# A change to a kernel

A Trainium2 kernel in raw Bass. Each change is traced through the code before it is run; then its result is given, and at the end why.

## The inputs

From the reference program:

~~~python
D_MODEL = 2048
BATCH = 1
SEQ = 256
DEPTH = 1
D_MIX = D_MODEL
SB_HEAD_DIM = 64
SB_WIDTH = D_MIX // 4
SB_HEADS = SB_WIDTH // SB_HEAD_DIM
SSM_WIDTH = D_MIX // 4
SSM_GROUP_CH = 16
SSM_GROUPS = SSM_WIDTH // SSM_GROUP_CH
SSM_STATE = 64
DIFF_WIDTH = D_MIX - SB_WIDTH - SSM_WIDTH
DIFF_HEAD_DIM = 64
DIFF_V_DIM = 2 * DIFF_HEAD_DIM
DIFF_HEADS = DIFF_WIDTH // DIFF_V_DIM
IN_COLS = 3 * SB_WIDTH + SSM_WIDTH + 3 * DIFF_WIDTH
N_GROUPS = 4
EXPERTS_PER_GROUP = 8
N_EXPERTS = N_GROUPS * EXPERTS_PER_GROUP
TOP_K_IN_GROUP = 2
D_EXPERT = D_MODEL // 4
Q_BLOCK = 128
EPS = 1e-6
kernel_name = 'hybrid_sb_s5_diffattn_hmoe'
~~~

The reference program's inputs, by name, type and shape:

~~~text
x: float32 [1, 256, 2048]
norm_mix_g: float32 [1, 2048]
w_in: float32 [1, 2048, 5120]
sb_norm_g: float32 [1, 512]
ssm_lam_re: float32 [1, 32, 64]
ssm_lam_im: float32 [1, 32, 64]
ssm_b_re: float32 [1, 32, 64, 16]
ssm_b_im: float32 [1, 32, 64, 16]
ssm_c_re: float32 [1, 32, 16, 64]
ssm_c_im: float32 [1, 32, 16, 64]
ssm_d: float32 [1, 32, 16]
ssm_log_dt: float32 [1, 32]
ssm_w_glu: float32 [1, 512, 512]
ssm_b_glu: float32 [1, 512]
ssm_norm_g: float32 [1, 512]
diff_lq1: float32 [1, 64]
diff_lk1: float32 [1, 64]
diff_lq2: float32 [1, 64]
diff_lk2: float32 [1, 64]
diff_subln_g: float32 [1, 128]
w_out: float32 [1, 2048, 2048]
norm_ffn_g: float32 [1, 2048]
router_group_w: float32 [1, 2048, 4]
router_group_b: float32 [1, 4]
router_expert_w: float32 [1, 4, 2048, 8]
router_expert_b: float32 [1, 4, 8]
expert_w1: float32 [1, 32, 2048, 512]
expert_w3: float32 [1, 32, 2048, 512]
expert_w2: float32 [1, 32, 512, 2048]
final_norm_g: float32 [2048]
~~~

## The kernel

This version passes the check below. Parts that the changes do not touch are left out, as marked.

~~~python
import concourse.bass as bass
from concourse import mybir
from contextlib import ExitStack
import math
D = 2048
T = 256
P = 128
TB = T // P
DC = D // P
SBW = D // 4
SBH = SBW // 64
SSW = D // 4
SG, SN, SC = SSW // 16, 64, 16
ST = SG * SN // P
DFH = (D - SBW - SSW) // 128
IN_COLS = 3 * SBW + SSW + 3 * (D - SBW - SSW)
NG, EPG = 4, 8
NE = NG * EPG
DE = D // 4
EC = DE // P
EPS = 1e-6
# ... lines 22 to 24 left out
UW = 4096
# ... lines 26 to 37 left out
BLOCKS = ([("u", 0, 3 * SBW)] + [("sbq", 0, 0), ("sbk", 0, SBW), ("sbv", 0, 2 * SBW)]
          + [(k, i, 3 * SBW + SSW + o * (D - SBW - SSW) + 512 * i)
             for i in range(2) for o, k in enumerate(("dfq", "dfk", "dfv"))])
NB = len(BLOCKS)
OUT_UNITS = [[(8 * half + c, o) for c in range(8)] for o, half in ((0, 0), (1, 0))]
OUT_UNITS += [[(8 + c, o) for c in range(4) for o in (0, 1)], [(c, 2) for c in range(8)],
              [(12 + c, o) for c in range(4) for o in (0, 1)]]
OUT_UNITS += [[(8 * half + c, o) for c in range(8)] for o, half in ((2, 1), (3, 0), (3, 1))]
UNITS_A = 2 * NB + len(OUT_UNITS)
ROWS = 8 * UNITS_A
BUFS = 4
def rows_done(part):
    return 2 * (part + 1)
def rows_out(n):
    return 8 * (2 * NB + n)
# ... lines 53 to 60 stand in the diff
P_DF = P_SBN + 2
P_DFN = P_DF + 14
def build(nc, x, norm_mix_g, w_in, sb_norm_g, lam_re, lam_im, b_re, b_im, c_re, c_im, ssm_d, log_dt,
          w_glu, b_glu, ssm_norm_g, lq1, lk1, lq2, lk2, subln_g, w_out, norm_ffn_g,
          rg_w, rg_b, re_w, re_b, e_w1, e_w3, e_w2, final_g, out):
    F = mybir.dt.float32
# ... lines 67 to 73 left out
    with ctx:
        def sb(name, shape, dt=F):
            return ctx.enter_context(nc.sbuf_tensor(name, shape, dt))
        def sem(name):
            return ctx.enter_context(nc.semaphore(name))
# ... lines 79 to 81 left out
        reg_x = sb("reg_x", [P, TB * D])
        reg_t_at = -(-nc.sbuf_base // 32) * 32
        reg_t = sb("reg_t", [P, DC * T])
        reg_y_at = -(-nc.sbuf_base // 32) * 32
        reg_y = sb("reg_y", [P, DC * T])
        R = mybir.dt.float32r
        act_hi = nc.alloc_sbuf_tensor_at("act_hi", [P, DC, T], R, offset=reg_t_at)
        act_x = ring4[:, 2 * UW:3 * UW].rearrange("p (c t) -> p c t", t=T)
        act_lo = nc.alloc_sbuf_tensor_at("act_lo", [P, DC, T], R, offset=ring4_at + 4 * 2 * UW)
# ... lines 91 to 97 left out
        y_hi_t = nc.alloc_sbuf_tensor_at("y_hi_t", [P, D], R, offset=reg_t_at)
        y_lo_t = nc.alloc_sbuf_tensor_at("y_lo_t", [P, D], R, offset=reg_t_at + 4 * 2048)
        h_hi = nc.alloc_sbuf_tensor_at("h_hi", [P, TB, DC, P], R, offset=reg_d_at)
        h_lo = nc.alloc_sbuf_tensor_at("h_lo", [P, TB, DC, P], R, offset=reg_d_at + 4 * 4096)
# ... lines 102 to 109 left out
        def unit(s):
            return slot(s).rearrange("p (c n) -> p c n", n=512)
        def unit2(s):
            return slot(s).rearrange("p (c n) -> p c n", n=D)
        def v3(ap, b):
            return ap.rearrange("p (a b) -> p a b", b=b)
# ... lines 116 to 122 stand in the diff
        s_ab = reg_d[:, 0:2048].rearrange("p (k r j t) -> p k r j t", k=2, r=2, t=T)
        s_v = reg_d[:, 2048:3072].rearrange("p (r j t) -> p r j t", r=2, t=T)
        s_w = v3(reg_d[:, 3072:4096], 2 * T)
        s_df = reg_d[:, 4096:6144].rearrange("p (k r n) -> p k r n", k=2, r=2)
        s_s = [reg_x[:, 1024 + i * 1024:2048 + i * 1024].rearrange("p (r j t) -> p r j t", r=2, t=T) for i in range(2)]
        s_rr = [v3(reg_x[:, 3072 + i * 512:3584 + i * 512], T) for i in range(2)]
# ... lines 129 to 131 left out
        sq = v3(reg_s[:, 0:1024], T)
        sk = v3(reg_s[:, 1024:2048], T)
        sv = v3(reg_s[:, 3072:4096], 512)
        dq = v3(reg_d[:, 0:2048], T)
        dk = v3(reg_d[:, 2048:4096], T)
        dv = v3(reg_d[:, 6144:8192], 1024)
        glu_w = v3(reg_e[:, 0:2048], 512)
        glu_s = v3(reg_e[:, 2048:3072], T)
        nrm_sq = v3(reg_e[:, 3072:4096], T)
        sp_a = v3(reg_e[:, 4096:4864], 384)
        sp_e = v3(reg_e[:, 4864:5632], 384)
        sp_t = v3(reg_e[:, 5632:6400], 384)
        sb_w = v3(reg_e[:, 6400:7168], 384)
# ... lines 145 to 150 left out
        ident = sb("ident", [P, P])
        ones = sb("ones", [P, P])
# ... lines 153 to 163 left out
        prow = sb("prow", [DC, 4, P])
        pcol = sb("pcol", [P, 64])
        g_mix, g_ffn = pcol[:, 0:16], pcol[:, 16:32]
        g_sb, g_ssm, b_gl, d_sk = (pcol[:, 32 + 4 * i:36 + 4 * i] for i in range(4))
        g_df = pcol[:, 48:49]
        spar = reg_s[0:ST, 1024:1024 + 3 * P].rearrange("p (k n) -> p k n", n=P)
        sw = sb("sw", [P, 24, ST])
        scol = sw[:, 19:24, :]
        dt2 = sb("dt2", [ST, 2])
        ki = sb("ki", [P, ST], I32)
        crT = sb("crT", [P, 2, ST, 32])
        lamv = sb("lamv", [P, 4, 64])
        lam_s = sb("lam_s", [P, 8])
        rmsc = sb("rmsc", [P, 16])
        dfc = sb("dfc", [P, 2, 16])
        rw = sb("rw", [P, DC, 4 + NE])
        rbias = sb("rbias", [P, 4 + NE])
        g_rows = sb("g_rows", [P, DC])
        g_slot = lamv[:, 3, 0:2 * QG].rearrange("p (q k) -> p q k", k=2)
        rg = lamv[:, 2, 0:4 * QG].rearrange("p (b q k) -> p b q k", b=2, k=2)
        psb = [ctx.enter_context(nc.psum_tensor(f"ps{i}", [P, 512], F)) for i in range(4)]
        ps45 = ctx.enter_context(nc.psum_tensor("ps45", [P, 1024], F))
        psb += [ps45[:, 0:512], ps45[:, 512:1024]]
        psb += [ctx.enter_context(nc.psum_tensor(f"ps{i}", [P, 512], F)) for i in (6, 7)]
        pj, at = psb[0:4], psb[4:8]
        df_p0 = [at[r][:, 0:P] for r in range(2)]
        df_p1 = [at[r][:, P:3 * P] for r in range(2)]
        def out_bank(o, b):
            return (pj[b], pj[2 + b], at[2 + b], pj[b])[o]
# ... lines 193 to 199 left out
        x_in = [sem(f"x_in{i}") for i in range(2)]
        lam_in = sem("lam_in")
        par_in = sem("par_in")
# ... lines 203 to 207 left out
        gr_in = sem("gr_in")
        x2_in = sem("x2_in")
        fg_in = sem("fg_in")
        cst = sem("cst")
        b_zero = sem("b_zero")
        gchain = sem("gchain")
# ... lines 214 to 222 stand in the diff
        tr_done = sem("tr_done")
        tr_evac = sem("tr_evac")
        pT_done = sem("pT_done")
        pT_evac = sem("pT_evac")
        sp_done = sem("sp_done")
        sp_read = sem("sp_read")
        sT_done = sem("sT_done")
# ... lines 230 to 305 left out
        lg = v3(reg_s[:, 2048:2048 + 2 * 36], 36)
        sel = v3(reg_s[:, 2128:2128 + 2 * NE], NE)
        selb = reg_s[:, 2256:2256 + NE].bitcast(BF).rearrange("p (b e) -> p b e", e=NE)
        x_p = v3(reg_s[:, 2288:2288 + 2 * NE], NE)
# ... lines 310 to 314 left out
        x_sum = v3(reg_s[:, 2874:2876], 1)
        x_r = v3(reg_s[:, 2876:2880], 2)
        x_g = v3(reg_s[:, 2880:2884], 2)
# ... lines 318 to 324 left out
        x_t = v3(reg_t[:, 2048:2048 + ITEMS * NE], NE)
        r_ = lambda o, w: v3(rtmp[:, o:o + 2 * w], w)
# ... lines 327 to 331 left out
        xeT = [v3(t[:, 0:2048], QG * SLOT) for t in (reg_y, reg_s)]
        a1 = reg_y[:, 2048:2560]
        a3 = reg_y[:, 2560:3072]
        hs = reg_y[:, 3072:3328]
        hT = v3(reg_y[:, 3328:3584], SLOT)
        h_sq_t = reg_s[:, 0:2048].rearrange("p (k b n) -> p k b n", k=2, b=TB)
        def h_columns(b, k):
            return xt[:, b, 512 * k:512 * k + 512].rearrange("p (q c) -> p c q", c=DC)
        fg = slot(slot_of(0))[:, 0:D]
        junk = reg_y[:, 0:2048]
        fin = dfc[:, 0, 0:8]
# ... lines 343 to 350 left out
        def _(sp):
            for b in range(TB):
                sp.dma_start(xt[:, b, :], x_v[:, b, :]).then_inc(x_in[b], 16)
            sp.dma_start(spar[:, 0, :], lam_re.rearrange("l (j h) n -> (l j) (h n)", h=2)).then_inc(lam_in, 16)
            sp.dma_start(spar[:, 1, :], lam_im.rearrange("l (j h) n -> (l j) (h n)", h=2)).then_inc(lam_in, 16)
            sp.dma_start(dt2[:, :], log_dt.rearrange("l (j h) -> (l j) h", h=2)).then_inc(lam_in, 16)
            sp.dma_start(prow[:, 0, :], norm_mix_g.rearrange("l (c p) -> (l c) p", p=P)).then_inc(par_in, 16)
            sp.dma_start(prow[:, 1, :], norm_ffn_g.rearrange("l (c p) -> (l c) p", p=P)).then_inc(par_in, 16)
            for i, r in enumerate((sb_norm_g, ssm_norm_g, b_glu)):
                sp.dma_start(prow[4 * i:4 * i + 4, 2, :], r.rearrange("l (c p) -> (l c) p", p=P)).then_inc(par_in, 16)
            sp.dma_start(prow[12:16, 2, :], ssm_d.rearrange("l (q g) c -> (l q) (g c)", q=4)).then_inc(par_in, 16)
            sp.dma_start(prow[0:1, 3, :], subln_g).then_inc(par_in, 16)
# ... lines 363 to 376 left out
            for n in range(UNITS_A):
# ... lines 378 to 392 left out
                if n == 12:
                    sp.wait_ge(sy_used, ST)
                    for b in range(TB):
                        sp.dma_start(xt[:, b, :], x_v[:, b, :]).then_inc(x2_in, 16)
# ... lines 397 to 408 left out
            sp.dma_start(fg, final_g.unsqueeze(0).broadcast_to([P, D])).then_inc(fg_in, 16)
            for k in range(2 * TB):
                sp.wait_ge(f_out, k + 1)
                w = slice(D // 2 * (k % 2), D // 2 * (k % 2) + D // 2)
                sp.dma_start(out_v[:, k // 2, w], xt[:, k // 2, w]).then_inc(f_st, 16)
            sp.wait_ge(f_st, 16 * 2 * TB)
        @block.gpsimd
        def _(g):
# ... lines 417 to 422 left out
            link(G.memset(ident[:], 0.0))
            pick_ident = G.affine_select(out=ident[:, :], in_=ident[:, :], compare_op=ALU.not_equal, fill=1.0, base=0,
                                         pattern=[[-1, P]], channel_multiplier=1)
            pick_ident.then_inc(cst, 1)
            for t, val in ((ones, 1.0), (tri_neg, -1.0), (ones_neg, -1.0), (ident_b, 0.0), (ones_b, 1.0),
# ... lines 428 to 443 left out
            G.tensor_copy(iota_s[:, :], iota_i).then_inc(cst, 1)
# ... lines 445 to 461 left out
            def x_low(chunks):
                for c in chunks:
                    g.wait_ge(row_used, R0 - DC + X_ORDER.index(c) + 1)
                    G.tensor_tensor(act_lo[:, c, :], act_x[:, c, :], act_hi[:, c, :], ALU.subtract).then_inc(x_lo, 1)
# ... lines 466 to 477 left out
            g.wait_ge(rk_ready, 2)
            with g.Fori(1, ITEMS) as i_:
                item_landed(g.value_load(ids[0:1, ds(i_, 1)], min_val=0, max_val=NE - 1))
        @block.scalar
        def _(a):
# ... lines 483 to 498 stand in the diff
                    i = row[0]
                    u, c = i // 8, i % 8
                    if c == 0:
                        a.wait_ge(ring_in[u % SLOTS_A], 16 * (u // SLOTS_A + 1))
                    if i - R0 >= BUFS:
# ... lines 504 to 516 stand in the diff
                a.wait_ge(row_used, 16 * (n_ + 1))
                for k in range(2):
                    src = pj[2 * (n_ % 2) + k]
                    if kind == "u":
                        last = A.activation(uT[:, 2 * k:2 * k + 2, :], v3(src[:, :], T), cp)
                    elif kind in ("sbq", "dfq"):
                        q = sq if kind == "sbq" else dq
                        last = A.activation(q[:, 4 * i + 2 * k:4 * i + 2 * k + 2, :], v3(src[:, :], T), cp, scale=QSCALE)
                    elif kind in ("sbk", "dfk"):
                        kt = sk if kind == "sbk" else dk
                        last = A.activation(kt[:, 4 * i + 2 * k:4 * i + 2 * k + 2, :], v3(src[:, :], T), cp)
                    elif kind == "sbv":
                        last = A.activation(sv[:, k, :], src[:, :], cp)
                    else:
# ... lines 531 to 538 stand in the diff
            def decay(p):
                if p == 0:
                    a.wait_ge(s_decay, 1)
                    a.wait_ge(c_ready, 1)
                if p >= 2:
                    a.wait_ge(s_scan, p - 1)
                for i in range(2):
                    j = 2 * p + i
                    last = A.activation(s_rr[p % 2][:, i, 1:T], ones[:, 0:1].broadcast_to([P, T - 1]), cp, scale=scol[:, 0, j:j + 1])
                last.then_inc(s_decay, 1)
# ... lines 549 to 556 stand in the diff
            for p in range(2, 5):
                decay(p)
            evac(2)
            for p in range(5, ST // 2):
                decay(p)
            evac(3)
            highs(rows_done(Y_STEP[-1]))
            a.wait_ge(s_state, ST // 2)
# ... lines 565 to 575 left out
            A.activation(nrm_sq[:, :, :], yT[:, 4:8, :], ACT.Square).then_inc(nsq, 1)
            highs(rows_done(P_SB))
            a.wait_ge(nsum, 1)
            A.activation(rstd_t, at[2][:, 0:T], ACT.Sqrt, scale=1.0 / SSW, bias=lam_s[:, 6:7]).then_inc(nrt, 1)
            for hp in range(SBH // 2):
# ... lines 581 to 588 left out
                A.activation(sp_e[:, :, :], sp_a[:, :, :], ACT.Exp, scale=-1.0).then_inc(z_abs, 2)
# ... lines 590 to 600 left out
                A.activation(yT[:, hp, :], at[2][:, 0:T], cp).then_inc(sbo_evac, 1)
# ... lines 602 to 606 left out
            A.activation(nrm_sq[:, :, :], yT[:, 0:4, :], ACT.Square).then_inc(nsq, 1)
            highs(rows_done(P_SBN))
            a.wait_ge(nsum, 2)
            A.activation(rstd_t, at[3][:, 0:T], ACT.Sqrt, scale=1.0 / SBW, bias=lam_s[:, 6:7]).then_inc(nrt, 1)
            a.wait_ge(lam_sum, 1)
            A.activation(lam_s[:, 2:4], lam_s[:, 0:2], ACT.Exp).then_inc(lam_exp, 1)
            def df_exp(h):
                a.wait_ge(d_max, h + 1)
                nm, su = dfc[:, h % 2, 0:4], dfc[:, h % 2, 4:8]
                for r in range(2):
                    A.activation(df_p0[r], df_p0[r], ACT.Exp, bias=nm[:, r:r + 1], accum_out=su[:, r:r + 1])
                    last = A.activation(df_p1[r], df_p1[r], ACT.Exp, bias=nm[:, 2 + r:3 + r], accum_out=su[:, 2 + r:3 + r])
                last.then_inc(d_exp, 1)
            def df_copy(h):
                a.wait_ge(d_pv, h + 1)
                A.activation(yT[:, 8 + h, :], at[3][:, (h % 2) * T:(h % 2) * T + T], cp).then_inc(d_y, 1)
            def df_squares(k):
                a.wait_ge(d_y, 4 * k + 4)
                A.activation(v3(df_sq, T), yT[:, 8 + 4 * k:12 + 4 * k, :], ACT.Square).then_inc(nsq, 1)
            def df_roots(k):
                a.wait_ge(nsum, 3 + k)
                a.wait_ge(ny, 2 + k)
                for i in range(2):
                    last = A.activation(df_rt[:, 512 * i:512 * i + 512], at[i][:, :], ACT.Sqrt, scale=1.0 / P, bias=lam_s[:, 6:7])
                last.then_inc(nrt, 1)
            def y_high(k):
# ... lines 633 to 635 left out
                A.activation(act_hi[:, 4 * k:4 * k + 4, :], yT[:, 4 * k:4 * k + 4, :], cp).then_inc(y_hi, 1)
# ... lines 637 to 663 left out
            def h_squares(k):
                a.wait_ge(h_add, TB * (k + 1))
                w = slice(512 * k, 512 * k + 512)
                if k >= 2:
                    a.wait_ge(h_sq, k - 1)
                for b in range(TB):
                    last = A.activation(h_sq_t[:, k % 2, b, :], xt[:, b, w], ACT.Square, accum_out=fin[:, 4 * b + k:4 * b + k + 1])
                last.then_inc(h_sq, 1)
            def h_high(k):
                for b in range(TB):
                    A.activation(h_hi[:, b, :, 32 * k:32 * k + 32], h_columns(b, k), cp).then_inc(hp_hi, 1)
            def h_evac(n_):
                a.wait_ge(tr_done, DC // 2 + n_ + 1)
                for k in range(2):
                    c = 2 * n_ + k
                    last = A.activation(h_T[:, c, :], pj[2 + n_ % 2][:, k * T:(k + 1) * T], cp, scale=g_ffn[:, c:c + 1])
                last.then_inc(tr_evac, 1)
# ... lines 681 to 700 left out
            A.activation(ident_r[:, :], ident[:, :], cp).then_inc(id_r, 1)
            a.wait_ge(h_rs, 1)
            A.activation(rmsc[:, 4:6], rmsc[:, 2:4], ACT.Sqrt).then_inc(achain, 1)
            a.wait_ge(rt_m, 1)
            A.activation(r_ex, r_xg, ACT.Exp).then_inc(rt_e, 1)
            def a_silu(n_):
                a.wait_ge(e_hT, n_ + 1)
                a.wait_ge(e_h, n_ + 1)
                A.activation(hs, psb[2][:, 0:256], ACT.Silu).then_inc(e_silu, 1)
            def a_up(g_, n_, q):
# ... lines 711 to 713 left out
                A.activation(v3(a1, P), psb[0][:, :].rearrange("p (q f) -> p f q", f=EC), cp,
                             scale=g_slot[:, q, 0:1]).then_inc(e_a1, 1)
            def a_down(i_, n_, q):
                a.wait_ge(slot_free, used(n_, 6))
                a.wait_ge(e_comb, i_ * 8 + 1)
                for k in range(4):
                    A.activation(y_hi_t[64 * q:64 * q + 64, 512 * k:512 * k + 512],
                                 psb[3 + k // 2][64 * (k % 2):64 * (k % 2) + 64, :], cp).then_inc(e_yhi, 1)
# ... lines 722 to 735 left out
            for b in range(TB):
                if b:
                    a.wait_ge(f_sq, 1)
                for c in range(4):
                    a.wait_ge(e_acc, (extra + (ITERS - 1)) * 8 + 4 * b + c + 2)
                    w = slice(512 * c, 512 * c + 512)
                    last = A.activation(junk[:, w], xt[:, b, w], ACT.Square, accum_out=fin[:, 4 * b + c:4 * b + c + 1])
                last.then_inc(f_sq, 1)
                a.wait_ge(f_rs, 2 * b + 1)
                A.activation(rmsc[:, 4 + b:5 + b], rmsc[:, 2 + b:3 + b], ACT.Sqrt).then_inc(f_sq, 1)
        @block.vector
        def _(v):
# ... lines 748 to 754 left out
            def exp_rows(dst, src, k, f, t, kint):
# ... lines 756 to 758 left out
                link(V.tensor_scalar(k, t, MAGIC, -126.0, ALU.subtract, ALU.max))
                link(V.tensor_scalar(k, k, 127.0, None, ALU.min))
                link(V.scalar_tensor_tensor(f, k, -0.693359375, src, ALU.mult, ALU.add))
                link(V.scalar_tensor_tensor(f, k, 2.12194440054690583e-4, f, ALU.mult, ALU.add))
                link(V.tensor_scalar(t, f, 1.0 / 5040, None, ALU.mult))
                for c in (1.0 / 720, 1.0 / 120, 1.0 / 24, 1.0 / 6, 0.5, 1.0):
# ... lines 765 to 774 stand in the diff
            V.tensor_scalar(rmsc[:, 2:4], rmsc[:, 0:2], 1.0 / D, EPS, ALU.mult, ALU.add).then_inc(rstd_s, 1)
# ... lines 776 to 796 stand in the diff
            R = lambda i: sw[:, i, :]
            exp_rows(R(16), R(2), R(5), R(6), R(7), ki[:, :])
            link(V.tensor_tensor(R(2), R(0), R(16), ALU.mult))
            link(V.tensor_tensor(R(3), R(1), R(16), ALU.mult))
            c1 = 6.28125
# ... lines 802 to 853 left out
            def c_gains():
                v.wait_ge(cT_done, 2)
                fre = scol[:, 3, :].unsqueeze(2).broadcast_to([P, ST, 32])
                fim = scol[:, 4, :].unsqueeze(2).broadcast_to([P, ST, 32])
# ... lines 858 to 874 left out
            while w_ < T:
                if w_ == 64:
                    c_gains()
                pr, pi = (t.unsqueeze(2).broadcast_to([P, ST, w_]) for t in now)
                er, ei = ph[:, 0, :, 0:w_], ph[:, 1, :, 0:w_]
                if w_ < 128:
                    t1, t2, t3, t4 = (reg_d[:, 1024 * i:1024 * i + 1024].rearrange("p (j t) -> p j t", j=ST)[:, :, 0:w_] for i in range(4))
# ... lines 882 to 891 left out
                else:
                    t1 = reg_d[:, 0:2048].rearrange("p (j t) -> p j t", j=ST)
                    t2 = reg_d[:, 2048:4096].rearrange("p (j t) -> p j t", j=ST)
# ... lines 895 to 902 left out
            def s_pair(p):
                v.wait_ge(bu_done, 2 * p + 2)
                js = slice(2 * p, 2 * p + 2)
# ... lines 906 to 935 left out
            for p in range(ST // 2):
# ... lines 937 to 953 left out
            for i in range(2):
                link(V.tensor_tensor(lamv[:, 2 * i, :], lamv[:, 2 * i, :], lamv[:, 2 * i + 1, :], ALU.mult))
                last = V.reduce_sum(lam_s[:, i:i + 1], lamv[:, 2 * i, :], axis=AX)
# ... lines 957 to 966 left out
            link(V.tensor_tensor(lam_s[:, 4:5], lam_s[:, 2:3], lam_s[:, 3:4], ALU.subtract))
            link(V.tensor_scalar(lam_s[:, 5:6], lam_s[:, 4:5], LAM_INIT, None, ALU.add))
            link(V.tensor_scalar(g_df, g_df, 1.0 - LAM_INIT, None, ALU.mult))
            def df_max(h):
# ... lines 971 to 973 left out
                mx = dfc[:, h % 2, 8:12]
# ... lines 975 to 978 left out
                V.tensor_scalar(dfc[:, h % 2, 0:4], mx, -1.0, None, ALU.mult).then_inc(d_max, 1)
            def df_norm(h, n_):
                w = slice(T * (h % 4), T * (h % 4 + n_))
# ... lines 982 to 1032 left out
            for k in range(4):
                v.wait_ge(row_used, rows_out((5, 5, 6, 8)[k]))
                for b in range(TB):
                    w = slice(512 * k, 512 * k + 512)
                    V.tensor_tensor(xt[:, b, w], out_bank(k, b)[:, :], xt[:, b, w], ALU.add).then_inc(h_add, 1)
                if k:
                    h_low(k - 1)
            v.wait_ge(tr_done, DC)
# ... lines 1041 to 1043 left out
            last.then_inc(tr_evac, 1)
            v.wait_ge(h_sq, 4)
            link(V.reduce_sum(rmsc[:, 8:10], v3(fin, 4), axis=AX))
            V.tensor_scalar(rmsc[:, 2:4], rmsc[:, 8:10], 1.0 / D, EPS, ALU.mult, ALU.add).then_inc(h_rs, 1)
# ... lines 1048 to 1050 left out
            V.reciprocal(rmsc[:, 10:12], rmsc[:, 4:6]).then_inc(h_rs, 1)
# ... lines 1052 to 1088 left out
            link(V.tensor_tensor_scan(x_e, ones[:, 0:NE], x_n, 0.0, ALU.mult, ALU.add))
# ... lines 1090 to 1124 left out
            def gates():
# ... lines 1126 to 1136 left out
                rms2 = rmsc[:, 10:12].unsqueeze(2)
# ... lines 1138 to 1145 left out
            def v_gather(g_, nq, banks=BANKS):
                w = nq * SLOT
                for m in range(DC // 2):
                    v.wait_ge(e_gath, g_ * 8 + m + 1)
                    V.tensor_tensor(xeT[m // 4][:, 2 * (m % 4):2 * (m % 4) + 2, 0:w],
                                    v3(psb[banks[m % 3]][:, :], QG * SLOT)[:, :, 0:w],
                                    g_rows[:, 2 * m:2 * m + 2].unsqueeze(2).broadcast_to([P, 2, w]), ALU.mult).then_inc(e_gev, 1)
            def v_gates(g_):
                v.wait_ge(e_gs, g_ + 1)
                V.tensor_copy(lamv[:, 3, 0:2 * QG], psb[7][:, 0:2 * QG]).then_inc(e_gsev, 1)
                v.wait_ge(e_gsev, g_ + 1)
            def v_up(n_, q):
                v.wait_ge(slot_free, used(n_, 4))
                v.wait_ge(e_hT, n_ + 1)
                V.tensor_scalar(v3(a3, P), psb[1][:, :].rearrange("p (q f) -> p f q", f=EC), g_slot[:, q, 1:2], None,
                                ALU.mult).then_inc(e_a3, 1)
            def v_hidden(n_):
                v.wait_ge(e_silu, n_ + 1)
                V.tensor_tensor(hT[:, :, :], v3(psb[2][:, 256:512], SLOT), v3(hs, SLOT), ALU.mult).then_inc(e_h, 1)
            def v_down(n_, q):
                for k in range(4):
                    v.wait_ge(e_yhi, n_ * 4 + k + 1)
                    w = slice(512 * k, 512 * k + 512)
                    last = V.tensor_tensor(y_lo_t[64 * q:64 * q + 64, w], psb[3 + k // 2][64 * (k % 2):64 * (k % 2) + 64, :],
                                           y_hi_t[64 * q:64 * q + 64, w], ALU.subtract)
                last.then_inc(e_ylo, 1)
            def v_add(i_, ks):
                for k in ks:
                    b, c = k // 4, k % 4
                    v.wait_ge(e_comb, i_ * 8 + k + 2)
                    w = slice(512 * c, 512 * c + 512)
                    V.tensor_tensor(xt[:, b, w], psb[6 + k % 2][:, :], xt[:, b, w], ALU.add).then_inc(e_acc, 1)
            def v_turned(i_):
                v.wait_ge(e_st, i_ + 1)
                V.tensor_copy(selT[:, :], psb[5][:, 0:T]).then_inc(e_stev, 1)
# ... lines 1181 to 1230 left out
            for b in range(TB):
                v.wait_ge(f_sq, 2 * b + 1)
                link(V.reduce_sum(rmsc[:, 12 + b:13 + b], fin[:, 4 * b:4 * b + 4], axis=AX))
                V.tensor_scalar(rmsc[:, 2 + b:3 + b], rmsc[:, 12 + b:13 + b], 1.0 / D, EPS, ALU.mult, ALU.add).then_inc(f_rs, 1)
                v.wait_ge(f_sq, 2 * b + 2)
                V.reciprocal(rmsc[:, 6 + b:7 + b], rmsc[:, 4 + b:5 + b]).then_inc(f_rs, 1)
                v.wait_ge(f_rs, 2 * b + 2)
                for k in range(2):
                    w = slice(D // 2 * k, D // 2 * k + D // 2)
                    V.scalar_tensor_tensor(xt[:, b, w], xt[:, b, w], rmsc[:, 6 + b:7 + b], fg[:, w], ALU.mult, ALU.mult).then_inc(f_out, 1)
        @block.tensor
        def _(pe):
# ... lines 1243 to 1270 stand in the diff
                k, q = n_ // 4, n_ % 4
                TR(at[2 + n_ % 2][:, P * (n_ // 2):P * (n_ // 2) + P], bnat[:, k, 4 * q:4 * q + 4, :].rearrange("p a c -> p (a c)"), ident[:, :]).then_inc(bT_done, 1)
# ... lines 1273 to 1279 stand in the diff
                last.then_inc(cT_done, 1)
            row = [R0]
            def products(out, lhs, rhs, first, last_):
                for i, (p, q) in enumerate(((0, 0), (0, 1), (1, 0))):
                    last = M(out, lhs[p], rhs[q], start=first and i == 0, stop=last_ and i == 2, skip_group_check=True)
                return last
            def next_row():
                i = row[0]
                row[0] += 1
                pe.wait_ge(row_lo, i - R0 + 1)
                return w_hi[:, i % BUFS, :], w_lo[:, i % BUFS, :]
            def native_row(n_, cc, banks):
                u = 2 * n_ + cc // 8
# ... lines 1293 to 1299 stand in the diff
                        last = M(banks[b][:, :], act_x[:, cc, b * P:(b + 1) * P], w, start=cc == 0, stop=cc == DC - 1,
                                 skip_group_check=True)
                else:
                    for ct in range(4):
                        last = M(banks[ct // 2][:, (ct % 2) * T:(ct % 2) * T + T], w[:, ct * P:(ct + 1) * P], act_x[:, cc, :],
                                 start=cc == 0 and ct % 2 == 0, stop=cc == DC - 1, skip_group_check=True)
                return last
            def project(part):
                n_ = part // 8
                kind = BLOCKS[n_][0]
# ... lines 1310 to 1318 stand in the diff
                        native_row(n_, cc, banks).then_inc(row_used, 1)
                        continue
                    w = next_row()
                    if 16 * n_ + cc < R0 + DC:
                        pe.wait_ge(x_lo, X_ORDER.index(cc) + 1)
                    x_ = act_hi[:, cc, :], act_lo[:, cc, :]
                    if kind in ("sbv", "dfv"):
                        for b in range(TB):
                            last = products(banks[b][:, :], [t[:, b * P:(b + 1) * P] for t in x_], w, cc == 0, cc == DC - 1)
                    else:
                        for ct in range(4):
                            last = products(banks[ct // 2][:, (ct % 2) * T:(ct % 2) * T + T], [t[:, ct * P:(ct + 1) * P] for t in w], x_,
                                            cc == 0 and ct % 2 == 0, cc == DC - 1)
                    last.then_inc(row_used, 1)
            def s_in(pair):
# ... lines 1334 to 1339 left out
                for k in range(2):
                    for j in (2 * pair, 2 * pair + 1):
                        rows = slice(32 * (j % 4), 32 * (j % 4) + 32)
                        ins = M(at[j % 2][:, k * T:(k + 1) * T], bT[rows, k, j // 4, :], uT[rows, j // 4, :], start=True, stop=True)
                        if k:
                            ins.then_inc(bu_done, 1)
            def s_y(pair):
# ... lines 1347 to 1350 left out
                for k in range(2):
                    for j in (2 * pair, 2 * pair + 1):
                        i = j % 4
                        ins = M(at[2 + q % 2][32 * i:32 * i + 32, 0:T], crT[:, k, j, :], s_s[pair % 2][:, k, j % 2, :],
# ... lines 1355 to 1357 left out
            def glu():
                pe.wait_ge(glu_in, 16)
                pe.wait_ge(gelu_s, 4)
                for co in range(4):
                    for c in range(4):
                        last = M(at[co // 2][:, (co % 2) * T:(co % 2) * T + T], glu_w[:, c, co * P:(co + 1) * P], uT[:, c, :],
                                 start=c == 0, stop=c == 3)
                    last.then_inc(glu_done, 1)
            def sums4(n_, bank):
                pe.wait_ge(nsq, n_)
                for q in range(4):
                    last = M(bank[:, 0:T], ones[:, :], nrm_sq[:, q, :], start=q == 0, stop=q == 3)
                last.then_inc(nsum, 1)
            def sb_scores(hp):
# ... lines 1372 to 1376 left out
                rows = [slice(64 * k, 64 * k + 64) for k in range(2)]
                for k in range(2):
                    M(at[k][:, 0:T], sk[rows[k], hp, 0:P], sq[rows[k], hp, :], start=True, stop=True, skip_group_check=True)
                for k in range(2):
                    M(at[k][:, T:T + P], sk[rows[k], hp, P:T], sq[rows[k], hp, P:T], start=False, stop=True, skip_group_check=True)
                for k in range(2):
                    M(at[k][:, 0:P], ident_b[:, :], smask_b[:, :], start=False, stop=True, skip_group_check=True)
                    last = M(at[k][:, T:T + P], ident_b[:, :], smask_b[:, :], start=False, stop=True, skip_group_check=True)
                last.then_inc(z_done, 1)
            def sb_cum(hp):
                pe.wait_ge(z_sp, hp + 1)
                for k in range(2):
                    z = at[k]
                    M(z[:, 0:T], tri_neg[:, :], sp_t[:, k, 0:T], start=False, stop=True, skip_group_check=True)
                    M(z[:, P:T], ones_neg[:, :], sp_t[:, k, T:T + P], start=False, stop=True, skip_group_check=True)
                    last = M(z[:, T:T + P], tri_neg[:, :], sp_t[:, k, T:T + P], start=False, stop=True, skip_group_check=True)
                last.then_inc(z_cum, 1)
            def sb_out(hp):
# ... lines 1395 to 1399 left out
                for k in range(2):
                    h = 2 * hp + k
                    o = at[2][64 * k:64 * k + 64, :]
                    M(o[:, 0:T], sv[:, 0, 64 * h:64 * h + 64], sb_w[:, k, 0:T], start=True, stop=True)
                    last = M(o[:, P:T], sv[:, 1, 64 * h:64 * h + 64], sb_w[:, k, T:T + P], start=False, stop=True, skip_group_check=True)
                last.then_inc(sbo_done, 1)
            def df_scores(h):
# ... lines 1407 to 1414 left out
                rows = [slice(64 * r, 64 * r + 64) for r in range(2)]
                for r in range(2):
                    M(df_p0[r], dq[rows[r], h, 0:P], dk[rows[r], h, 0:P], start=True, stop=False, skip_group_check=True)
                for r in range(2):
                    M(df_p1[r], dq[rows[r], h, P:T], dk[rows[r], h, :], start=False, stop=False, skip_group_check=True)
                for r in range(2):
                    M(df_p0[r], ident_b[:, :], mask_b[:, 0, :], start=False, stop=True, skip_group_check=True)
                    last = M(df_p1[r][:, P:T], ident_b[:, :], mask_b[:, 1, :], start=False, stop=True, skip_group_check=True)
                last.then_inc(d_sc, 1)
            def df_tr(h):
# ... lines 1425 to 1427 left out
                for k in range(3):
                    last = TR(at[2][:, k * P:(k + 1) * P], df_a[:, k * P:(k + 1) * P], ident[:, :])
                last.then_inc(d_tr, 1)
            def df_out(h):
# ... lines 1432 to 1437 left out
                M(o, dv[:, 0, h * P:(h + 1) * P], df_aT[:, 0:T], start=True, stop=True)
                M(o[:, P:T], dv[:, 1, h * P:(h + 1) * P], df_aT[:, T:T + P], start=False, stop=True,
                  skip_group_check=True).then_inc(d_pv, 1)
            def df_sums(k):
                pe.wait_ge(nsq, 3 + k)
                pe.wait_ge(d_a, 4 * k + 4)
                for i in range(2):
# ... lines 1445 to 1450 stand in the diff
                steps[P_BT + k // 2].append((b_transpose, k))
            for k in range(ST // 2):
                steps[S_STEP[k]].append((s_in, k))
                steps[Y_STEP[k]].append((s_y, k))
            steps[P_GLU].append((glu,))
            steps[P_SB].append((sums4, 1, at[2]))
            for hp in range(SBH // 2):
                p = P_SB + 3 * hp
                steps[p].append((sb_scores, hp))
                steps[p + 2].append((sb_cum, hp))
                steps[p + 3].append((sb_out, hp))
            steps[P_SBN].append((sums4, 2, at[3]))
            for h in range(4):
                p = P_DF + 3 * h
                steps[p].append((df_scores, h))
                steps[p + 2].append((df_tr, h))
                steps[p + 3].append((df_out, h))
            steps[P_DFN].append((df_sums, 0))
            for part in range(8 * NB):
                project(part)
                for f, *args in steps[part]:
                    f(*args)
            def out_rows(n_, which=range(8)):
                for i in which:
                    cc, o = OUT_UNITS[n_][i]
                    if cc == 0:
                        pe.wait_ge(*((pj_evac, NB - 1), (pj_evac, NB), (d_y, DFH), (h_add, 2))[o])
                    w = next_row()
                    pe.wait_ge(y_lo, cc // 4 + 1)
                    if n_ >= len(OUT_UNITS) - SLOTS_A and i == 7:
                        pe.sem_inc(slot_free, 1)
                    for b in range(TB):
                        last = products(out_bank(o, b)[:, :], [t[:, cc, b * P:(b + 1) * P] for t in (act_hi, act_lo)], w,
                                        cc == 0, cc == DC - 1)
# ... lines 1485 to 1494 left out
            out_rows(2, range(2, 8))
            out_rows(3)
            pe.wait_ge(ny, 4)
            pe.sem_inc(slot_free, 2)
            def h_transpose(k):
# ... lines 1500 to 1513 stand in the diff
                    for b in range(TB):
                        last = M(at[0][:, 36 * b:36 * b + 36], h_T[:, c, b * P:(b + 1) * P], rw[:, c, :],
                                 start=c == 0 and b == 0, stop=c == DC - 1, skip_group_check=True)
                if k == 3:
                    last.then_inc(rt_done, 1)
# ... lines 1519 to 1533 left out
            def keep_clock(n_, bank, rhs):
                for _i in range(n_):
                    M(bank[:, :], ident[:, :], rhs, start=True, stop=True)
            keep_clock(4, psb[7], xt[:, 0, 0:512])
            pe.wait_ge(rt_sel, 1)
            M(at[1][:, 0:NE], before_b[:, :], selb[:, 0, :], start=True, stop=True)
            M(at[1][:, NE:2 * NE], before_b[:, :], selb[:, 1, :], start=True, stop=False)
            M(at[1][:, NE:2 * NE], ones_b[:, :], selb[:, 0, :], start=False, stop=True)
            M(at[2][:, 0:NE], ones_b[:, :], selb[:, 0, :], start=True, stop=False)
            M(at[2][:, 0:NE], ones_b[:, :], selb[:, 1, :], start=False, stop=True).then_inc(rk_done, 1)
# ... lines 1544 to 1548 left out
            def gather(g_, nq, banks=BANKS, chunks=range(DC)):
                w = nq * SLOT
                pe.wait_ge(e_sel, g_ + 1)
                for c in chunks:
                    bank, o = psb[banks[c // 2 % 3]], c % 2 * QG * SLOT
# ... lines 1554 to 1556 left out
                    for part in (h_hi, h_lo):
                        for b in range(TB):
                            last = M(bank[:, o:o + w], part[:, b, c, :], selS[:, b, 0:nq, :].rearrange("p q s -> p (q s)"),
# ... lines 1560 to 1563 left out
            def gates(g_, nq):
                pe.wait_ge(e_selw, g_ + 1)
                for q in range(nq):
                    for b in range(TB):
                        for k in range(2):
                            last = M(psb[7][64 * k:64 * k + 64, 2 * q:2 * q + 2], selS[:, b, q, :].bitcast(F), rg[:, b, q, :],
                                     start=b == 0 and q == 0, stop=b == 1, skip_group_check=True)
                last.then_inc(e_gs, 1)
            def up(n_, q, m, halves):
                for half in halves:
                    s = landed(n_, 2 * m + half)
                    for c in range(8):
                        cc = 8 * half + c
                        i = c % 2
                        last = M(psb[m][64 * i:64 * i + 64, :], xeT[half][:, c, 64 * q:64 * q + 64], unit(s)[:, c, :],
                                 start=cc < 2, stop=cc >= DC - 2)
                    last.then_inc(slot_free, 1)
            def turn(n_):
                for m, (ready, src) in enumerate(((e_a1, a1), (e_a3, a3))):
                    pe.wait_ge(ready, n_ + 1)
                    for f in range(EC):
                        last = M(psb[2][:, 256 * m + 64 * f:256 * m + 64 * f + 64], src[:, f * P:(f + 1) * P], stack2[:, :],
                                 start=True, stop=True)
                last.then_inc(e_hT, 1)
            def down(n_):
                pe.wait_ge(e_h, n_ + 2)
                for half in range(2):
                    s = landed(n_, 4 + half)
                    for f in range(2):
                        for i in range(4):
                            last = M(psb[3 + i // 2][64 * (i % 2):64 * (i % 2) + 64, :], hT[:, 2 * half + f, :],
                                     unit2(s)[:, f, 512 * i:512 * i + 512],
                                     start=half == 0 and f == 0, stop=half == 1 and f == 1)
                    last.then_inc(slot_free, 1)
            def combine(i_, ks):
                for k in ks:
                    b, c = k // 4, k % 4
                    w = slice(512 * c, 512 * c + 512)
                    if k >= 2:
                        pe.wait_ge(e_acc, i_ * 8 + k)
                    M(psb[6 + k % 2][:, :], selT[:, b * P:b * P + P], y_hi_t[:, w], start=True, stop=False)
                    M(psb[6 + k % 2][:, :], selT[:, b * P:b * P + P], y_lo_t[:, w], start=False, stop=True).then_inc(e_comb, 1)
            def slots_to_rows(i_, h):
                for b in range(TB):
                    last = M(psb[5][:, b * P:b * P + P], selS[:, b, QE * h:QE * h + QE, :].rearrange("p q s -> p (q s)"),
# ... lines 1609 to 1650 left out
            keep_clock(4, psb[7], xt[:, 0, 0:512])
            pe.wait_ge(hp_lo, 4 * TB)
            pe.wait_ge(id_r, 1)
            gather(0, QG, BANKS_0, range(0, DC // 2))
            pe.wait_ge(e_gev, 4)
            up(0, 0, 0, (0,))
            gather(0, QG, BANKS_0, range(DC // 2, DC))
# ... lines 1658 to 1669 left out
            keep_clock(4, psb[0], unit2(slot_of(5))[:, 0, 0:512])
# ... lines 1671 to 1678 left out
_OUTS = [((1, T, D), 'float32')]
def kernel(**inputs):
# ... lines 1681 to 1686 left out
    for name in _INS:
        a = _np.ascontiguousarray(inputs[name])
        arrays[f"in_{name}_dram"] = a
        args.append(nc.dram_tensor(f"in_{name}_dram", a.shape, _mybir.dt.from_np(a.dtype), kind="ExternalInput").ap())
    for i, (shape, dtype) in enumerate(_OUTS):
        dt = _mybir.dt.from_np(_np.dtype(dtype))
        args.append(nc.dram_tensor(f"out_{i}_dram", shape, dt, kind="ExternalOutput").ap())
# ... lines 1694 to 1697 left out
~~~

## The check

Each version is built for the chip and then run in the instruction-level simulator with its race detector on. The run must end, and the outputs must be finite and agree with the reference within bounds. A version can fail by a data race, a semaphore race, a deadlock, NaN or inf, wrong values, a read of memory that it has not written, or a refusal by the build. The simulator fills memory that was never written with NaN and refuses most reads of bytes that still belong to an earlier tile.

## Change 1, to the kernel above

~~~diff
--- before.py
+++ after.py
@@ -53,8 +53,8 @@
 R0 = 72
 X_ORDER = [(R0 + i) % DC for i in range(DC)]
 P_BT = 4
-S_STEP = [9] + [14 + 27 * k // 10 for k in range(ST // 2 - 1)]
-Y_STEP = [16 + (27 * k + 9) // 10 for k in range(ST // 2)]
+S_STEP = [9] + [15 + 27 * k // 10 for k in range(ST // 2 - 1)]
+Y_STEP = [17 + (27 * k + 9) // 10 for k in range(ST // 2)]
 P_GLU = Y_STEP[-1] + 3
 P_SB = P_GLU + 4
 P_SBN = P_SB + 3 * (SBH // 2) + 1
@@ -116,7 +116,9 @@
         xt = v3(reg_x[:, :], D)
         h_T = v3(reg_y[:, :], T)
         yT = v3(reg_y[:, :], T)
-        xn = v3(reg_y[:, :], D)
+        x_sqr = v3(reg_y[:, :], D)
+        rms_d = v3(reg_y[:, 0:2 * P], P)
+        rms_b = reg_y[:, 2 * P:2 * P + T]
         uT = yT[:, 4:8, :]
         ph = reg_e[:, :].rearrange("p (k j t) -> p k j t", k=2, t=T)
         bT = reg_x[:, 0:1024].rearrange("p (k q n) -> p k q n", k=2, n=P)
@@ -214,9 +216,11 @@
         vchain = sem("vchain")
         achain = sem("achain")
         xsum = sem("xsum")
-        xnorm_v = sem("xnorm_v")
+        eps_set = sem("eps_set")
+        rms_diag = sem("rms_diag")
+        rms_mm = sem("rms_mm")
         tr_evac_v = sem("tr_evac_v")
-        xnorm = sem("xnorm")
+        rms_row = sem("rms_row")
         rstd_s = sem("rstd_s")
         x_hi = sem("x_hi")
         x_lo = sem("x_lo")
@@ -483,16 +487,16 @@
             A = nc.scalar
             cp = ACT.Copy
             half = D // 2
+            a.wait_ge(eps_set, 1)
+            A.activation(dfc[:, 0, 0:1], lam_s[:, 6:7], ACT.Sqrt)
             a.wait_ge(x_in[0], 16)
-            A.activation(xn[:, 0, :], xt[:, 0, :], ACT.Square, accum_out=rmsc[:, 0:1]).then_inc(xsum, 1)
+            A.activation(x_sqr[:, 0, :], xt[:, 0, :], ACT.Square, accum_out=rmsc[:, 0:1]).then_inc(xsum, 1)
             a.wait_ge(x_in[1], 16)
-            A.activation(xn[:, 1, 0:half], xt[:, 1, 0:half], ACT.Square, accum_out=rmsc[:, 14:15]).then_inc(xsum, 1)
+            A.activation(x_sqr[:, 1, 0:half], xt[:, 1, 0:half], ACT.Square, accum_out=rmsc[:, 14:15]).then_inc(xsum, 1)
             a.wait_ge(rstd_s, 1)
             A.activation(rmsc[:, 4:6], rmsc[:, 2:4], ACT.Sqrt).then_inc(achain, 1)
-            a.wait_ge(rstd_s, 2)
-            for i in range(2):
-                w = slice(half * i, half * i + half)
-                A.activation(xn[:, 0, w], xt[:, 0, w], cp, scale=rmsc[:, 6:7]).then_inc(xnorm, 1)
+            a.wait_ge(rms_mm, 1)
+            A.activation(rms_b, at[3][:, T:2 * T], cp).then_inc(rms_row, 1)
             row = [R0]
             def highs(done):
                 while row[0] < min(done + BUFS, ROWS):
@@ -504,13 +508,6 @@
                         a.wait_ge(row_used, i - BUFS + 1)
                     A.activation(w_hi[:, i % BUFS, :], unit(u % SLOTS_A)[:, c, :], cp).then_inc(row_hi, 1)
                     row[0] += 1
-            a.wait_ge(pT_evac, 1)
-            for n_ in range(0, DC // 2, 2):
-                a.wait_ge(tr_done, n_ + 1)
-                for k in range(2):
-                    c = 2 * n_ + k
-                    last = A.activation(act_x[:, c, :], pj[n_ % 4][:, k * T:(k + 1) * T], cp, scale=g_mix[:, c:c + 1])
-                last.then_inc(tr_evac, 1)
             def evac(n_):
                 kind, i, _c = BLOCKS[n_]
                 highs(16 * (n_ + 1))
@@ -531,8 +528,8 @@
                         last = A.activation(dv[:, k, 512 * i:512 * i + 512], src[:, :], cp)
                 last.then_inc(pj_evac, 1)
             evac(0)
-            a.wait_ge(xnorm, 2)
-            a.wait_ge(xnorm_v, 2)
+            a.wait_ge(tr_done, DC // 2)
+            a.wait_ge(xsum, 3)
             a.wait_ge(bT_done, 8)
             for i in range(2):
                 A.activation(bT[:, :, i:4:2, :], at[2 + i][:, :].rearrange("p (k q n) -> p k q n", k=2, n=P), cp).then_inc(bT_evac, 1)
@@ -549,8 +546,7 @@
             decay(0)
             decay(1)
             evac(1)
-            a.wait_ge(tr_evac_v, DC // 4)
-            a.wait_ge(tr_evac, DC // 4)
+            a.wait_ge(tr_evac_v, DC)
             for k in range(4):
                 last = A.activation(act_hi[:, 4 * k:4 * k + 4, :], act_x[:, 4 * k:4 * k + 4, :], cp)
             last.then_inc(x_hi, 1)
@@ -765,10 +761,10 @@
                     link(V.scalar_tensor_tensor(t, t, c, f, ALU.add, ALU.mult))
                 link(V.tensor_scalar(kint, k, 127.0, 2.0 ** 23, ALU.add, ALU.mult))
                 link(V.scalar_tensor_tensor(dst, t, 1.0, kint.bitcast(F), ALU.add, ALU.mult))
-            V.memset(lam_s[:, 6:7], EPS)
+            V.memset(lam_s[:, 6:7], EPS).then_inc(eps_set, 1)
             v.wait_ge(x_in[1], 16)
             half = D // 2
-            V.scalar_tensor_tensor(xn[:, 1, half:], xt[:, 1, half:], 1.0, xt[:, 1, half:], ALU.mult, ALU.mult,
+            V.scalar_tensor_tensor(x_sqr[:, 1, half:], xt[:, 1, half:], 1.0, xt[:, 1, half:], ALU.mult, ALU.mult,
                                    accum_out=rmsc[:, 15:16]).then_inc(xsum, 1)
             v.wait_ge(xsum, 3)
             link(V.tensor_tensor(rmsc[:, 1:2], rmsc[:, 14:15], rmsc[:, 15:16], ALU.add))
@@ -776,21 +772,21 @@
             v.wait_ge(achain, 1)
             V.reciprocal(rmsc[:, 6:8], rmsc[:, 4:6]).then_inc(rstd_s, 1)
             v.wait_ge(rstd_s, 2)
-            for i in range(2):
-                w = slice(half * i, half * i + half)
-                V.tensor_scalar(xn[:, 1, w], xt[:, 1, w], rmsc[:, 7:8], None, ALU.mult).then_inc(xnorm_v, 1)
+            v.wait_ge(cst, 1)
+            for b in range(TB):
+                last = V.tensor_scalar(rms_d[:, b, :], ident[:, :], rmsc[:, 6 + b:7 + b], None, ALU.mult)
+            last.then_inc(rms_diag, 1)
             v.wait_ge(lam_in, 16 * 3)
             V.tensor_copy(spar[:, 2, :].rearrange("p (h n) -> p h n", h=2),
                           dt2[:, :].unsqueeze(2).broadcast_to([ST, 2, 64])).then_inc(sp_done, 1)
             v.wait_ge(pT_done, 1)
-            V.tensor_copy(pcol[:, 0:49], at[0][:, 0:49]).then_inc(pT_evac, 1)
+            V.tensor_copy(pcol[:, 0:49], at[3][:, 0:49]).then_inc(pT_evac, 1)
             v.wait_ge(pT_evac, 1)
-            for n_ in range(1, DC // 2, 2):
-                v.wait_ge(tr_done, n_ + 1)
-                for k in range(2):
-                    c = 2 * n_ + k
-                    last = V.tensor_scalar(act_x[:, c, :], pj[n_ % 4][:, k * T:(k + 1) * T], g_mix[:, c:c + 1], None, ALU.mult)
-                last.then_inc(tr_evac_v, 1)
+            v.wait_ge(rms_row, 1)
+            for c in range(DC):
+                v.wait_ge(tr_done, c // 2 + 1)
+                V.scalar_tensor_tensor(act_x[:, c, :], psb[c // 2][:, (c % 2) * T:(c % 2) * T + T], g_mix[:, c:c + 1], rms_b,
+                                       ALU.mult, ALU.mult).then_inc(tr_evac_v, 1)
             v.wait_ge(sT_done, 1)
             V.tensor_copy(sw[:, 0:3, :], at[1][:, 0:3 * ST].rearrange("p (k j) -> p k j", j=ST)).then_inc(sp_read, 1)
             v.wait_ge(sp_read, 1)
@@ -1243,28 +1239,36 @@
             M = nc.tensor.matmul
             TR = nc.tensor.transpose
             pe.wait_ge(cst, 1)
-            for m in range(DC // 2):
-                if m % 4 == 0:
-                    pe.wait_ge(xnorm, m // 4 + 1)
-                    pe.wait_ge(xnorm_v, m // 4 + 1)
-                if m >= 4:
-                    pe.wait_ge(tr_evac if m % 2 == 0 else tr_evac_v, (m - 4) // 2 + 1)
+            def x_transposes(m, b):
                 for k2 in range(2):
-                    for b in range(TB):
-                        c = 2 * m + k2
-                        last = TR(pj[m % 4][:, k2 * T + b * P:k2 * T + b * P + P], xn[:, b, c * P:(c + 1) * P], ident[:, :])
-                last.then_inc(tr_done, 1)
-                if m == 1:
-                    pe.wait_ge(par_in, 16 * 7)
-                    for i in range(3):
-                        TR(at[0][:, 16 * i:16 * i + 16], prow[:, i, :], ident[0:16, 0:16])
-                    TR(at[0][:, 48:49], prow[0:1, 3, :], ident[0:1, 0:1]).then_inc(pT_done, 1)
-                if m == 3:
-                    pe.wait_ge(sp_done, 1)
-                    for i in range(3):
-                        last = TR(at[1][:, 16 * i:16 * i + 16], spar[:, i, :], ident[0:16, 0:16])
-                    last.then_inc(sT_done, 1)
-            pe.wait_ge(cst, 2)
+                    c = 2 * m + k2
+                    last = TR(psb[m][:, k2 * T + b * P:k2 * T + b * P + P], xt[:, b, c * P:(c + 1) * P], ident[:, :])
+                return last
+            last_m = DC // 2 - 1
+            pe.wait_ge(x_in[0], 16)
+            for m in range(last_m):
+                x_transposes(m, 0)
+            pe.wait_ge(par_in, 16 * 7)
+            for i in range(3):
+                TR(at[3][:, 16 * i:16 * i + 16], prow[:, i, :], ident[0:16, 0:16])
+            TR(at[3][:, 48:49], prow[0:1, 3, :], ident[0:1, 0:1]).then_inc(pT_done, 1)
+            pe.wait_ge(x_in[1], 16)
+            for m in range(last_m):
+                x_transposes(m, 1).then_inc(tr_done, 1)
+                if m == 2:
+                    pe.wait_ge(cst, 2)
+                    pe.wait_ge(rms_diag, 1)
+                    M(at[3][:, T:2 * T], ones[:, :], rms_d.rearrange("p b t -> p (b t)"), start=True, stop=True).then_inc(rms_mm, 1)
+            pe.wait_ge(pT_evac, 1)
+            pe.wait_ge(rms_row, 1)
+            x_transposes(last_m, 0)
+            x_transposes(last_m, 1).then_inc(tr_done, 1)
+            def s_transpose():
+                pe.wait_ge(tr_evac_v, 12)
+                pe.wait_ge(sp_done, 1)
+                for i in range(3):
+                    last = TR(at[1][:, 16 * i:16 * i + 16], spar[:, i, :], ident[0:16, 0:16])
+                last.then_inc(sT_done, 1)
             def b_transpose(n_):
                 if n_ == 0:
                     pe.wait_ge(b_in, 16 * 4)
@@ -1273,7 +1277,7 @@
             def c_transpose(k):
                 if k == 0:
                     pe.wait_ge(c_in, 16 * 4)
-                    pe.wait_ge(pT_evac, 1)
+                    pe.wait_ge(tr_evac_v, DC)
                     pe.wait_ge(sp_read, 1)
                 for q in range(4):
                     last = TR(at[k][:, P * q:P * q + P], (cnat, cnat2)[k][:, q, :, :].rearrange("p d n -> p (d n)"), ident[:, :])
@@ -1293,7 +1297,7 @@
                 if cc % 8 == 0:
                     pe.wait_ge(ring_in[u % SLOTS_A], 16 * (u // SLOTS_A + 1))
                 if n_ == 0:
-                    pe.wait_ge(tr_evac if cc // 2 % 2 == 0 else tr_evac_v, cc // 4 + 1)
+                    pe.wait_ge(tr_evac_v, max(cc + 1, 4))
                 w = unit(u % SLOTS_A)[:, cc % 8, :]
                 if BLOCKS[n_][0] == "sbv":
                     for b in range(TB):
@@ -1310,9 +1314,6 @@
                 if part % 8 == 0:
                     if n_ >= 2:
                         pe.wait_ge(pj_evac, n_ - 1)
-                    elif n_ == 0:
-                        pe.wait_ge(tr_evac, 3)
-                        pe.wait_ge(tr_evac_v, 3)
                 banks = pj[2 * (n_ % 2):2 * (n_ % 2) + 2]
                 for cc in (2 * (part % 8), 2 * (part % 8) + 1):
                     if 16 * n_ + cc < R0:
@@ -1445,6 +1446,7 @@
                     last = M(at[i][:, :], ones[:, :], df_sq[:, 512 * i:512 * i + 512], start=True, stop=True)
                 last.then_inc(nsum, 1)
             steps = [[] for _i in range(8 * NB)]
+            steps[0].append((s_transpose,))
             for k in range(2):
                 steps[3 + k].append((c_transpose, k))
             for k in range(8):
@@ -1500,14 +1502,14 @@
                 pe.wait_ge(h_add, TB * (k + 1))
                 for m in (2 * k, 2 * k + 1):
                     if m >= 2:
-                        pe.wait_ge(tr_evac, DC // 4 + m - 1)
+                        pe.wait_ge(tr_evac, m - 1)
                     for k2 in range(2):
                         for b in range(TB):
                             c = 2 * m + k2
                             last = TR(pj[2 + m % 2][:, k2 * T + b * P:k2 * T + b * P + P], xt[:, b, c * P:(c + 1) * P], ident[:, :])
                     last.then_inc(tr_done, 1)
             def h_logits(k):
-                pe.wait_ge(tr_evac, DC // 4 + 2 * k + 2)
+                pe.wait_ge(tr_evac, 2 * k + 2)
                 if k == 0:
                     pe.wait_ge(rw_in, 16 * 7)
                 for c in range(4 * k, 4 * k + 4):
~~~

### Trace

1. The hunks in order.
 - Constants: `S_STEP` entries after the first and all of `Y_STEP` move one step later. `P_GLU` and later steps follow.
 - Views: `xn` becomes `x_sqr`. `rms_d` (reg_y columns 0:256) and `rms_b` (256:512) are new.
 - Semaphores: `xnorm` and `xnorm_v` go. `eps_set`, `rms_diag`, `rms_mm` and `rms_row` come.
 - Scalar: an early Sqrt into `dfc`. The scaling of x goes, and a copy of `at[3][:, T:2 * T]` to `rms_b` comes. Its half of the `act_x` evacuation goes.
 - Scalar waits: the `bT` evacuation waits `tr_done` 8 and `xsum` 3. The high parts wait `tr_evac_v` 16.
 - Vector: the memset increments `eps_set`. `rms_d` is diag(1/rms). `pcol` is read from `at[3]`. All 16 chunks are evacuated by Vector.
 - Tensor: raw x is transposed into `psb[0..7]`. The parameter transposes and the row-sum matmul use `at[3]`. `s_transpose` moves to step 0. Waits in `c_transpose`, `native_row`, `project`, `h_transpose` and `h_logits` change.

2. Steps. ST is 16, so `S_STEP` = 9, 15, 17, 20, 23, 25, 28, 31 and `Y_STEP` = 17, 20, 23, 26, 28, 31, 34, 36. `P_GLU` is 39, `P_SB` 43, `P_SBN` 56, `P_DF` 58 and `P_DFN` 72. NB is 10, so `steps` has 80 entries and the last index, 72, is in range.
 Does an evacuation now deadlock? `decay(4)` waits `s_scan` 3, which needs `s_in(2)` at step 17. PE needs `evac(1)`, issued before it, only at part 24. `decay(7)` waits `s_scan` 6, pair 5, step 25, and PE stops for `evac(2)` only at part 32; `evac(2)` precedes `decay(5)`. No cycle shows in the printed lines. The exact places of `evac(4)` and later are left out.

3. reg_y writes. `x_sqr` covers all 4096 columns: Scalar writes 0:3072 and Vector 3072:4096. Vector writes `rms_d` only after `xsum` 3 and `rstd_s` 2, so the Scalar squares have completed. Scalar writes `rms_b` after `rms_mm`, which follows `rms_diag`. `uT` is columns 1024:2048, disjoint from `rms_d` and `rms_b`. All these views have writers before their reads.

4. Early Sqrt. `lam_s[:, 6:7]` is written by the memset and read after `eps_set` 1. The `dfc` column is overwritten by `df_max` much later, behind chains that run through Scalar. Closed.

5. Release of reg_x. `bT` overlays xt columns 0:1024. Readers of xt are the PE transposes, the Scalar squares and the Vector square. `tr_done` receives 7 increments in the loop and one from `x_transposes(last_m, 1)`, total 8 = `DC // 2`. `xsum` 3 covers the squares. Closed. `h_evac` waits `DC // 2 + n_ + 1`, so the offset of 8 also remains right.

6. Counts of `tr_evac`. The old Scalar loop ran for n_ = 0, 2, 4, 6 and gave 4 = `DC // 4`. That loop is gone and the h waits drop `DC // 4`: for m = 2 the wait is 1, and for k = 3 it is 8. Consistent.

7. Banks in the first projection. Chunk c sits in `psb[c // 2]`. `native_row` for n_ = 0 writes `pj[0]` and `pj[1]`, holding chunks 0 to 3, and waits `max(cc + 1, 4)`. That covers both bank release and the operand `act_x[:, cc]`. For cc = 15 the wait is 16. `s_transpose` writes `at[1]` = psb5, holding chunks 10 and 11, and waits 12. `c_transpose` waits 16 before `at[0]`, and it runs at step 3, before `b_transpose` at step 4 writes `at[2]` and `at[3]`. Closed.

8. Deadlock in the preamble. PE: `pT_done`, transposes m = 0, 1, 2, wait `rms_diag`, matmul, `rms_mm`, m = 3 to 6, wait `pT_evac` and `rms_row`, m = 7. Scalar needs `rms_mm` for `rms_row`. Vector gives `rms_diag` before waiting `pT_done`, then waits `rms_row`. Each wait is met by an earlier instruction. The lines ahead of the second `cst` increment are partly left out, and PE already waited for 2 before. No cycle.

9. Values. Multiplying `ones` by diag(1/rms) broadcasts the row of 1/rms over all partitions. `act_x` = xT × g × rms_b, the same normalisation up to rounding. The matmul's `start=True` clears bits, not data, in psb7, so the 49 parameter columns survive. Values are right.

10. Bank psb7 (`at[3]`), before the last transposes. Three engines use it. PE writes columns 0:49 and raises `pT_done`. Vector reads them: `V.tensor_copy(pcol[:, 0:49], at[3][:, 0:49]).then_inc(pT_evac, 1)`. PE also issues `M(at[3][:, T:2 * T], ones[:, :], ...)`. Scalar then reads `at[3][:, T:2 * T]`.
 What orders the matmul against Vector's read? The matmul waits `cst` 2 and `rms_diag` 1. `rms_diag` is raised before the copy, so it puts nothing after the copy. `pe.wait_ge(pT_evac, 1)` stands after the loop, too late. From the other side the copy waits only `lam_in` and `pT_done`; `pT_done` precedes the matmul on PE. Vector's `rms_row` wait comes after the copy. So nothing orders the two accesses.
 Columns are disjoint, but both are in one 2 KiB bank over all four quadrants. The Trainium skill's PSUM page says two engines on the same bank and quadrant at once collide, disjoint columns included, with no hardware arbitration.

11. Could timing separate them? PE most likely reaches m == 2 early, because 1/rms needs squares, a Sqrt and a reciprocal after x lands. It then sits on `rms_diag`. When Vector raises it, PE starts a 256-column fp32 matmul while Vector performs one short copy into `spar` and then reads psb7, since `pT_done` and `lam_in` are probably met. The windows are close and may well overlap. The Scalar read of columns 256:512 has no order against Vector's read either: it waits only `rms_mm`. That is a second pair on the same bank.

12. Other accesses of psb7. `x_transposes(7, 0)` waits `pT_evac` and `rms_row`, so both readers are finished. The later Vector read of chunks 14 and 15 waits `tr_done` 8. Closed.

13. Weighing. Waits, counts, values and overlays close in the printed lines. The one open place is psb7: the PE matmul, and the Scalar read after it, against Vector's `pcol` copy, same bank and quadrants, without a semaphore between them and close in time. If the checker compares only bytes, the disjoint columns would let it through, which leaves a real chance of passing. The forecast is a PSUM bank conflict reported as a data race.

Verdict before the run: it fails with a data race (chance of passing: 36 in 100).

### Result

The version failed with a data race.

~~~text
PsumBankConflict: PSUM bank conflict (core 0): PE WRITE(ps7) and the earlier DVE READ(ps7) both use PSUM bank 7, partitions 0-31, and nothing orders them: the earlier instruction is DVE instruction #9 and engine PE is only synchronized with DVE instructions through #7.
Prior Instruction I-1514 : DVE TensorCopy wait:S[pT_done]>=1 out=[dt.float32@pcol_set:[[64, 128], [1, 49]]] in=[dt.float32@ps7_set:[[512, 128], [1, 49]]]  update:S[pT_evac]++1
Current Instruction I-2949 :  PE Matmult wait:S[rms_diag]>=1 out=[dt.float32@ps7_set+256:[[512, 128], [1, 256]]] in=[dt.float32@reg_y_set:[[4096, 128], [1, 256]], dt.float32@ones_set:[[128, 128], [1, 128]]] start_tensor_calc=True stop_tensor_calc=True tile_size=(128, 128) tile_position=(0, 0)  update:S[rms_mm]++1
~~~

## Trying a fix

Step 10 found it: I-1514, DVE #9, is the `pcol` copy and I-2949 the `rms_mm` matmul, both on psb7; PE's synchronization reaches only DVE #7. `pT_evac` must be awaited before the matmul, which also orders Scalar's read through `rms_mm`.

~~~diff
--- before.py
+++ after.py
@@ -1259,6 +1259,6 @@
                     pe.wait_ge(cst, 2)
                     pe.wait_ge(rms_diag, 1)
+                    pe.wait_ge(pT_evac, 1)
                     M(at[3][:, T:2 * T], ones[:, :], rms_d.rearrange("p b t -> p (b t)"), start=True, stop=True).then_inc(rms_mm, 1)
-            pe.wait_ge(pT_evac, 1)
             pe.wait_ge(rms_row, 1)
             x_transposes(last_m, 0)
~~~

The matmul now follows Vector's copy, and the Scalar read follows the matmul, so the three uses of psb7 are in order. No cycle arises: PE raises `pT_done` earlier, and Vector's copy precedes its `rms_row` wait. The moved wait still precedes the last transposes. What remains is a fault this first message hid, such as an overlay or a schedule constraint in left-out lines after the step shift. Chance of passing: 83 in 100.

The patched version passed the check.

The run confirms the added order: the version passes, though it was not run on a chip. The patch cures the fault and keeps the change whole. It gives up the overlap of the row-sum matmul, and of the PE instructions queued behind it, with Vector's `spar` and `pcol` copies and the `lam_in` wait before them. The later `pT_evac` wait needed no replacement, since the earlier one stands ahead in PE's queue. The printed lines show no other place to mend.

## Why change 1 failed

The rule that decides the case goes by bank and quadrant, so disjoint columns do not help; the message states it for the bank and partitions, and the Trainium skill's PSUM page gives it for the chip.

Before the change the copy read `at[0]` (`psb[4]`, the first half of `ps45`), and `c_transpose` waited `pT_evac` before writing there.

A chip would be harmed when the two coincide: the PSUM page gives `PSUM_COLLISION` and mostly wrong data for the reader.

The trace in hindsight. Step 10 decided the case.

One wording in it is false: "the copy waits only `lam_in` and `pT_done`". Vector's queue has also passed `x_in[1]`, `xsum` 3, `vchain` 1, `achain` 1, `rstd_s` 2 and `cst` 1; none of them follows the matmul, so the finding stands. Step 11's "it waits only `rms_mm`" is inexact in the same way: Scalar's queue has also passed `eps_set` 1, both `x_in` waits and `rstd_s` 1, none of which follows Vector's copy.

The step lists, the count of 8 for `tr_done` and the `tr_evac` waits recount correctly. Step 11 on timing is a guess; the message rests on missing order, not on overlap. Step 13's doubt about a byte-only checker is settled: it goes by bank. The second pair, Scalar's read against Vector's, is real in the failing version; the patched version orders it through `pT_evac`, the matmul and `rms_mm`. Step 2 beyond `evac(3)` rests on left-out lines.

To carry over. When a change places two results in different columns of one PSUM bank and in the same quadrants, check that every two accesses there by different engines, reads included, are ordered one way or the other; a semaphore that the reading engine raises before its read does not show that the read is done.
